# A change to a kernel

A Trainium2 kernel in raw Bass for eight cores. Each change is traced through the code before it is run; then its result is given, and at the end why.

## The inputs

From the reference program:

~~~python
D_MODEL = 1024
BATCH = 8
SEQ = 2048
DEPTH = 1
DEC_BATCH = 128
DEC_SEQ = 8
PAST_LEN = 16384
PAGE_SIZE = 128
D_CONV = D_MODEL
CONV_WIDTH = 3
POOL_WINDOWS = (2, 4, 8, 16)
N_POOL_GROUPS = len(POOL_WINDOWS)
D_POOL = D_MODEL
POOL_GROUP = D_POOL // N_POOL_GROUPS
POOL_BUF = max(POOL_WINDOWS) - 1
D_FF = 4 * D_MODEL
D_IN_ALL = 3 * D_CONV + D_POOL + 2 * D_MODEL
EPS = 1e-6
kernel_name = "gated_conv_pool_hybrid_step"
def setup_inputs(seed: int = 0) -> dict:
    key = jax.random.key(seed)
    ks = jax.random.split(key, 16)
    n = jax.random.normal
    f32 = jnp.float32
    return {
        "x_prompt": n(ks[0], (BATCH, SEQ, D_MODEL), f32),
        "x_sample": n(ks[1], (DEC_BATCH, DEC_SEQ, D_MODEL), f32),
        "state_conv": n(ks[2], (DEPTH, DEC_BATCH, CONV_WIDTH - 1, D_CONV), f32),
        "state_pool": n(ks[3], (DEPTH, DEC_BATCH, POOL_BUF, D_POOL), f32),
        "g_pre_mix": 1.0 + 0.05 * n(ks[4], (DEPTH, D_MODEL), f32),
        "w_in": n(ks[5], (DEPTH, D_MODEL, D_IN_ALL), f32) * D_MODEL ** -0.5,
        "b_gate": 0.1 * n(ks[6], (DEPTH, 2 * D_MODEL), f32),
        "w_conv": n(ks[7], (DEPTH, CONV_WIDTH, D_CONV), f32) * CONV_WIDTH ** -0.5,
        "w_out_conv": n(ks[8], (DEPTH, D_CONV, D_MODEL), f32) * D_CONV ** -0.5,
        "w_pool_group": n(ks[9], (DEPTH, N_POOL_GROUPS, POOL_GROUP, POOL_GROUP), f32) * POOL_GROUP ** -0.5,
        "pool_scale": 1.0 + 0.05 * n(ks[10], (DEPTH, D_POOL), f32),
        "w_o": n(ks[11], (DEPTH, D_MODEL, D_MODEL), f32) * D_MODEL ** -0.5,
        "g_post_mix": 1.0 + 0.05 * n(ks[12], (DEPTH, D_MODEL), f32),
        "g_pre_mlp": 1.0 + 0.05 * n(ks[13], (DEPTH, D_MODEL), f32),
        "w_up": n(ks[14], (DEPTH, D_MODEL, D_FF), f32) * D_MODEL ** -0.5,
        "w_down": n(ks[15], (DEPTH, D_FF, D_MODEL), f32) * D_FF ** -0.5,
        "g_post_mlp": 1.0 + 0.05 * n(jax.random.fold_in(key, 99), (DEPTH, D_MODEL), f32),
    }
~~~

## The kernel

This version passes the check below. Parts that the changes do not touch are left out, as marked.

~~~python
import numpy as np
from contextlib import ExitStack
import concourse.bass as bass
import concourse.mybir as mybir
from concourse.bass_utils import run_bass_kernel_spmd
F32 = mybir.dt.float32
BF16 = mybir.dt.bfloat16
ALU = mybir.AluOpType
AF = mybir.ActivationFunctionType
SZ = {F32: 4, BF16: 2}
D = 1024
KC = 8
DFF = 4096
EPS = 1e-6
NCORES = 8
POOL_W = (2, 4, 8, 16)
def _prod(xs):
    r = 1
    for x in xs:
        r *= int(x)
    return r
class _Op:
    __slots__ = ("eng", "fn", "deps", "signal", "pos", "dma", "name", "sig", "wait_val")
    def __init__(self, eng, fn, name):
        self.eng = eng
        self.fn = fn
        self.deps = set()
        self.signal = True
        self.pos = None
        self.dma = None
        self.name = name
        self.sig = None
        self.wait_val = None
class Prog:
    ENG = ("pe", "act", "dve", "pool", "sp")
    def __init__(self, nc):
        self.nc = nc
        self.engs = {"pe": nc.tensor, "act": nc.scalar, "dve": nc.vector,
                     "pool": nc.gpsimd, "sp": nc.sync}
        self.streams = {e: [] for e in self.ENG}
        self.recs = {}
        self.dma_cnt = {}
        self.out_dmas = []
# ... lines 44 to 81 left out
    def _acc1(self, op, key, lo, hi, p0, p1, is_write):
# ... lines 83 to 99 left out
        self.recs[key] = new
    def add(self, eng, fn, reads=(), writes=(), signal=True, name="", dma=None):
        op = _Op(eng, fn, name)
        op.signal = signal
        op.dma = dma
# ... lines 105 to 111 left out
        return op
    def dma(self, q, out, in_, semkey, name="", is_output=False, deps=(), **kw):
        cnt = self.dma_cnt.get(semkey, 0) + 16
        self.dma_cnt[semkey] = cnt
        op = self.add(q, lambda e: e.dma_start(out=out, in_=in_, **kw), reads=[in_], writes=[out],
                      name=name, dma=(semkey, cnt))
        op.deps.update(deps)
        if is_output:
            self.out_dmas.append(op)
        return op
    def mm(self, out, lhsT, rhs, start, stop, signal=None, chain=False):
        sig = stop if signal is None else signal
        kw = dict(skip_group_check=True) if chain else {}
        return self.add("pe", lambda e: e.matmul(out, lhsT, rhs, start=start, stop=stop, **kw),
                        reads=[lhsT, rhs], writes=[out], signal=sig, name="mm")
    def tr(self, out, in_, ident, signal=True):
        return self.add("pe", lambda e: e.transpose(out, in_, ident), reads=[in_, ident], writes=[out],
                        signal=signal, name="tr")
    def act(self, out, in_, func, bias=None, scale=None, accum_out=None, name="act"):
        kw = {}
        if bias is not None:
            kw["bias"] = bias
        if scale is not None:
            kw["scale"] = scale
        if accum_out is not None:
            kw["accum_out"] = accum_out
        rd = [in_] + [x for x in (bias, scale) if x is not None and not isinstance(x, (int, float))]
        wr = [out] + ([accum_out] if accum_out is not None else [])
        return self.add("act", lambda e: e.activation(out, in_, func, **kw), reads=rd, writes=wr, name=name)
    def tt(self, eng, out, in0, in1, op, name="tt"):
        return self.add(eng, lambda e: e.tensor_tensor(out, in0, in1, op), reads=[in0, in1], writes=[out], name=name)
    def ts(self, eng, out, in0, s1, s2, op0, op1=None, name="ts"):
        rd = [in0] + [x for x in (s1, s2) if x is not None and not isinstance(x, (int, float))]
        if op1 is None:
            return self.add(eng, lambda e: e.tensor_scalar(out, in0, s1, s2, op0), reads=rd, writes=[out], name=name)
        return self.add(eng, lambda e: e.tensor_scalar(out, in0, s1, s2, op0, op1), reads=rd, writes=[out], name=name)
    def stt(self, eng, out, in0, scalar, in1, op0, op1, name="stt"):
        rd = [in0, in1] + ([scalar] if not isinstance(scalar, (int, float)) else [])
        return self.add(eng, lambda e: e.scalar_tensor_tensor(out, in0, scalar, in1, op0, op1),
                        reads=rd, writes=[out], name=name)
    def copy(self, eng, out, in_, name="copy"):
        if eng == "act":
            return self.act(out, in_, AF.Identity, name=name)
        return self.add(eng, lambda e: e.tensor_copy(out, in_), reads=[in_], writes=[out], name=name)
    def memset(self, eng, out, val, name="memset"):
        return self.add(eng, lambda e: e.memset(out, val), writes=[out], name=name)
    def emit(self, stack):
        nc = self.nc
        sems = {}
        for e in ("pe", "act", "dve", "pool"):
            sems[e] = stack.enter_context(nc.semaphore("s_" + e))
        for k in self.dma_cnt:
            sems[("dma", k)] = stack.enter_context(nc.semaphore("d_" + str(k)))
        fin = _Op("sp", None, "final")
        fin.deps = set(self.out_dmas)
# ... lines 167 to 206 left out
                        ins.then_inc(sems[("dma", op.dma[0])], 16)
# ... lines 208 to 224 left out
T = 2176
NP = 2048
NT = 17
TGS = [(0, 512, "p"), (512, 512, "p"), (1024, 512, "p"), (1536, 512, "p"), (2048, 128, "s")]
HTG = [(0, 1), (2, 3, 4)]
HBASE = [0, 1024]
NSEQ = 16
O_H = 0
O_A = 34816
O_PL = O_A + 18432
O_T = O_PL + 9216
O_SPT = O_T + 24832
O_M = O_SPT + 7680
O_S = O_M + 18432
AR_BYTES = 210112
NCH = 33
O_W = 138432
LOW = 8
O_WPG = O_W + NCH * 2048
class Weights:
    def __init__(self, steps, loads):
        first, last = {}, {}
        for s, st in enumerate(steps):
# ... lines 248 to 269 left out
def build_program():
    nc = bass.Bass("TRN2", target_bir_lowering=False)
    P = Prog(nc)
    def din(name, shape):
        return nc.dram_tensor(name, list(shape), F32, kind="ExternalInput").ap()
    def dout(name, shape):
        return nc.dram_tensor(name, list(shape), F32, kind="ExternalOutput").ap()
# ... lines 277 to 298 left out
    x1_d = nc.dram_tensor("x1_d", [NT, 128, D], F32, kind="Internal").ap()
    def xsrc(i):
        return x_p[i * 128:(i + 1) * 128, :] if i < 16 else x_s[:, :]
    def ydst(i):
        return y_p[i * 128:(i + 1) * 128, :] if i < 16 else y_s[:, :]
    stack = ExitStack()
    with stack:
        sb = lambda name, shape, dt: stack.enter_context(nc.sbuf_tensor(name, shape, dt))
        AR = sb("AR", [128, AR_BYTES // 2], BF16)
        IDB = sb("IDB", [128, 128], BF16)
        CS = sb("CS", [128, 72], F32)
        STT_ = sb("STAT", [128, 64], F32)
        ZO = sb("ZO", [128, KC, 2], F32)
        UO = sb("UO", [128, KC, 15], F32)
        SCT = sb("SCT", [128, KC, 32], F32)
        FAC = sb("FAC", [128, 5, 16], F32)
        PS = stack.enter_context(nc.psum_tensor("PS", [128, 8, 512], F32))
        def arv(off, dt, shape):
            return _view(AR, off, dt, shape)
        HH = [arv(O_H, BF16, [KC, 1024]), arv(O_H + 16384, BF16, [KC, 1152])]
        WPG = arv(O_WPG, BF16, [4, 2, 256])
        def hk(k, a, b):
            hf = 0 if a < 1024 else 1
            return HH[hf][:, k, a - HBASE[hf]:b - HBASE[hf]]
        def h_tile(i):
            hf = 0 if i < 8 else 1
            l = i * 128 - HBASE[hf]
            return HH[hf][:, :, l:l + 128]
# ... lines 327 to 330 left out
        def cs(col, n=1):
            return CS[:, col:col + n]
        stat_ctr = [0]
        def stat():
            i = stat_ctr[0] % 63
            stat_ctr[0] += 1
            return STT_[:, i:i + 1]
        clock = [0]
        bank_used = [0] * 8
        def touch(b):
            clock[0] += 1
            bank_used[b] = clock[0]
        def bank():
            b = min((i for i in range(8) if i not in held), key=lambda i: bank_used[i])
            touch(b)
            return b
        held = set()
        def grab():
            b = bank()
            held.add(b)
            return b
        def drop(b):
            held.discard(b)
            touch(b)
        def bank2():
            b = min(range(0, 8, 2), key=lambda i: max(bank_used[i], bank_used[i + 1]))
            touch(b)
            touch(b + 1)
            return b
        def pair(b):
            return bass.AP(PS, b * 512, [[4096, 128], [1, D]])
        ctr = {}
        def rot(key, n):
            i = ctr.get(key, 0) % n
            ctr[key] = ctr.get(key, 0) + 1
            return i
        def rstd_from(ss):
            P.act(ss, ss, AF.Sqrt, bias=cs(C_EPS), scale=1.0 / D, name="sqrt")
            P.add("dve", lambda e: e.reciprocal(ss, ss), reads=[ss], writes=[ss], name="rstd")
            return ss
        def bcast(v):
            return bass.AP(v.tensor, 0, [[0, 128], [1, D]])
        steps = []
        loads = {}
        def step(w, fn):
            steps.append({"w": w, "f": fn})
        XS = [arv(O_M + i * 4096, F32, [D]) for i in range(11)]
        Z = [arv(O_T + i * 4112, F32, [1028]) for i in range(2)]
        ZX = arv(O_SPT, F32, [1028])
        ZSX = [arv(O_T + 8224 + i * 640, F32, [16, 10]) for i in range(2)]
        XV = [arv(O_T + 9504 + i * 2048, F32, [512]) for i in range(2)]
        TCV = [arv(O_T + 13600 + i * 2048, F32, [512]) for i in range(2)]
        XN = [arv(O_T + 17696 + i * 2048, BF16, [D]) for i in range(3)]
        UC = [arv(O_T + i * 2112, F32, [527]) for i in range(3)]
        S1 = [arv(O_T + 6336 + i * 2048, F32, [512]) for i in range(2)]
        S2 = [arv(O_T + 10432 + i * 2048, F32, [512]) for i in range(2)]
        USX = [arv(O_T + 14528 + i * 1472, F32, [16, 23]) for i in range(2)]
        TMPC = arv(O_T + 17472, F32, [16])
        PB = arv(O_T + 17536, F32, [527])
        QB = arv(O_T + 19648, F32, [527])
        PSX = arv(O_T + 21760, F32, [16, 23])
        QSX = arv(O_T + 23232, F32, [16, 23])
        SPT = arv(O_SPT, F32, [KC, 240])
        o = O_S + 5376
        XR_, MT_, HN_ = [], [], []
        XR_.append([arv(o + i * 4096, F32, [D]) for i in range(3)])
        MT_.append([o + 12288, O_S])
        HN_.append([arv(o + 24576 + i * 2048, BF16, [D]) for i in range(5)])
        GPM = arv(o + 16384, F32, [D])
        GPL = arv(o + 20480, F32, [D])
        XR_.append([arv(76992 + i * 4096, F32, [D]) for i in range(3)])
        MT_.append([68800, O_S])
        HN_.append([arv(b_, BF16, [D]) for b_ in (89280, 91328, 72896, 74944)])
        assert o + 24576 + 5 * 2048 <= O_W + LOW * 2048
        def chunk(key, c):
            base = O_W + (W.window[key] + c) * 2048
            return arv(base, BF16, [KC, 128])
        def block(key):
            return arv(O_W + W.window[key] * 2048, BF16, [KC, 512])
        P.dma("act", CS[:, 0:64], consts, "const")
        xload = {}
        def load_x(i, deps=()):
            xload[i] = P.dma("sp", XS[i % 11], xsrc(i), "x%d" % (i % 11), name="xload", deps=deps)
        IDF = arv(O_T + 9504, F32, [128])
        P.memset("pool", IDF, 0.0)
# ... lines 416 to 424 left out
        def late_setup():
            for g, w in enumerate(POOL_W):
                P.ts("dve", FAC[:, g, :], FAC[:, 4, :], float(w), None, ALU.min)
                P.add("dve", lambda e, g=g: e.reciprocal(FAC[:, g, :], FAC[:, g, :]),
                      reads=[FAC[:, g, :]], writes=[FAC[:, g, :]], name="recip")
                P.ts("dve", FAC[:, g, :], FAC[:, g, :], float(w), None, ALU.mult)
                P.ts("dve", cs(C_PS + 2 * g, 2), cs(C_PS + 2 * g, 2), 1.0 / w, None, ALU.mult)
            P.dma("sp", SCT[:, :, :], st_conv, "stc", name="stload")
        def to_hT(src, i, gcol):
            b = bank()
# ... lines 435 to 441 left out
        def x_norm(i, eng="dve"):
            x = XS[i % 11]
            ss = stat()
            P.act(XN[i % 3], x, AF.Square, accum_out=ss, name="sq")
            rstd_from(ss)
            P.ts(eng, XN[i % 3], x, ss, None, ALU.mult, name="xn")
        def x_tr(i):
            to_hT(XN[i % 3], i, C_GM)
# ... lines 450 to 456 left out
        def a_keys(h, j):
            return [("a", h, j, c) for c in range(3)] if h == 0 else [("a", h, j)]
        def a_mm(j, tg, banks, cols=None, cset=(0, 1, 2)):
            h = 0 if tg < 2 else 1
            c0, n, kind = TGS[tg]
            lo, hi = cols or (0, n)
            for c in cset:
                wt = chunk(("a", 0, j, c), 0) if h == 0 else chunk(("a", h, j), c)
                for k in range(KC):
                    P.mm(PS[:, banks[c], lo:hi], wt[:, k, :], hk(k, c0 + lo, c0 + hi), start=(k == 0), stop=(k == KC - 1))
# ... lines 467 to 501 left out
            def f():
                for fn in pre:
                    fn()
                banks = (bank(), bank(), bank())
                a_mm(j, tg, banks)
                a_ew(j, tg, banks)
                for fn in post:
                    fn()
            step(a_keys(0 if tg < 2 else 1, j), f)
        def warm(n):
            b = bank()
            wide = bass.AP(IDB, 0, [[128, 128], [0, 4], [1, 128]])
            for i in range(n):
                P.mm(PS[:, b, :].rearrange("p (a t) -> p a t", t=128), IDB[:, :], wide, start=True, stop=True,
                     signal=(i == n - 1))
# ... lines 517 to 537 left out
        def head2():
            bk = (bank(), bank(), bank())
            a_mm(1, 0, bk)
            x_norm(4, "pool")
            a_ew(1, 0, bk)
            x_norm(5, "pool")
# ... lines 544 to 566 left out
        for n_ in range(9):
            x_at[n_] = (8 + n_,)
        for n_, (j, tg) in enumerate(order):
# ... lines 570 to 585 left out
        def u_unit(j, tg):
# ... lines 587 to 616 left out
            E = 15 + nn
# ... lines 618 to 640 left out
            if kind == "s":
                P.copy("act", SPT[:, j, :].rearrange("p (s t) -> p s t", t=15), uc[:, :, 8:23])
            elif tg in (1, 3):
                P.copy("act", UO[:, j, :], uc[:, 512:527])
        def m_unit(m, tg):
# ... lines 646 to 667 left out
        def phase_b(h):
            tgs = HTG[h]
            for j in range(2):
                for tg in tgs:
                    step([("u", h, 0)], lambda j=j, tg=tg: u_unit(j, tg))
            for g in range(4):
                for mm_ in range(2):
                    m = 2 * g + mm_
                    for tg in tgs:
                        def f(m=m, tg=tg, g=g, mm_=mm_):
                            m_unit(m, tg)
                            if g < 3:
                                u_unit(2 * g + 2 + mm_, tg)
                        step([("m", h, m)] + ([("u", h, g + 1)] if g < 3 else []), f)
        for nh in range(2):
            loads[("o", nh)] = dict(n=4, at=LOW + 4 * nh)
        O_KEYS = [("o", 0), ("o", 1)]
        def s_buf(i):
            v = 0 if i < 8 else 1
            return (XR_[v][i % 3], arv(MT_[v][i % 2], F32, [D]), arv(MT_[v][i % 2], BF16, [D]),
                    HN_[v][i % len(HN_[v])])
        def load_xr(i):
            P.dma("sp", s_buf(i)[0], xsrc(i), "xr%d" % (i % 3), name="xreload")
        s_bank = {}
        x1_store = {}
        def s_mm(i):
            l = i * 128 - HBASE[0 if i < 8 else 1]
            b2 = bank2()
            for nh in range(2):
                wo = block(("o", nh))
                for k in range(KC):
                    P.mm(PS[:, b2 + nh, :], mgT[:, k, l:l + 128], wo[:, k, :], start=(k == 0), stop=(k == KC - 1))
            s_bank[i] = b2
        def s_b1(i):
            b2 = s_bank.pop(i)
            pm = pair(b2)
            ss = stat()
            xr, mt, mtj, hn = s_buf(i)
            P.act(mtj, pm, AF.Square, accum_out=ss, name="sq_mix")
            rstd_from(ss)
            P.stt("dve", mt, pm, ss, GPM, ALU.mult, ALU.mult, name="mixn")
            touch(b2)
            touch(b2 + 1)
            P.tt("pool", xr, mt, xr, ALU.add, name="x1")
        def s_b2(i):
            x1, mt, mtj, hn = s_buf(i)
            x1_store[i] = P.dma("sp", x1_d[i, :, :], x1, "x1s%d" % (i % 3), name="x1store")
            ss = stat()
            P.act(hn, x1, AF.Square, accum_out=ss, name="sq_x1")
            rstd_from(ss)
            P.stt("dve", hn, x1, ss, GPL, ALU.mult, ALU.mult, name="hn")
            if i + 3 < NT and (i >= 8 or i + 3 < 8):
                load_xr(i + 3)
            dst = h_tile(i)
            key = "ts%d" % (i % 6)
            cnt = P.dma_cnt[key] = P.dma_cnt.get(key, 0) + 16
            P.add("sp", lambda e: e.dma_start_transpose(out=dst, in_=hn), reads=[hn], writes=[dst], name="xpose",
                  dma=(key, cnt))
        def b0_first():
            P.dma("sp", SPT[:, :, :], st_pool, "stp", name="stload")
            P.dma("sp", GPM, bcast(g_post_mix), "gpm")
            P.dma("sp", GPL, bcast(g_pre_mlp), "gpl")
            for i in range(3):
                load_xr(i)
        n0 = len(steps)
        phase_b(0)
        f0 = steps[n0]["f"]
        steps[n0]["f"] = lambda: (b0_first(), f0())
        for j in range(8):
            for n_, tg in enumerate(HTG[1]):
                pre, post, w = [], [], a_keys(1, j)
                if n_ == 0:
                    post = [lambda j=j: s_mm(j)]
                    post += [lambda j=j: s_b1(j)]
                    w = w + O_KEYS
                elif n_ == 1:
                    post = [lambda j=j: s_b2(j)]
                a_unit(j, tg, pre, post)
                steps[-1]["w"] = w
        n1 = len(steps)
        phase_b(1)
        n_b = len(steps)
        def b_last():
            P.dma("sp", ncp, ZO[:, :, :], "so0", is_output=True)
            P.dma("sp", npp, UO[:, :, :], "so1", is_output=True)
            P.dma("sp", ncs, SCT[:, :, :], "so2", is_output=True)
            P.dma("sp", nps, SPT[:, :, :], "so3", is_output=True)
        HT = [list(range(0, 8)), list(range(8, 16))]
        SMP = 16
        mlp_loads = {}
        def at_step(s, fn):
            mlp_loads.setdefault(s, []).append(fn)
        O_Y = 100352
        W0, W1, W2, W3 = (144576 + i * 16384 for i in range(4))
        LAY = [
            dict(ts=118784, u=[100352 + i * 2048 for i in range(9)],
                 raw=[171200 + i * 6144 for i in range(3)], a22=[189632 + i * 2048 for i in range(4)],
                 ws=[[197824 + e * 6144 + i * 2048 for i in range(3)] for e in range(2)], s1=None,
                 b=[W0, W2, W1, W3], t1=[116736 + i * 4096 for i in range(4)],
                 cr2=[133120 + i * 2048 for i in range(4)], cl2=[67584 + i * 2048 for i in range(4)]),
            dict(ts=O_Y, u=[W1 + i * 2048 for i in range(8)] + [189632],
                 raw=[W3, W3 + 6144, W0], a22=[W3 + 12288, W3 + 14336, W0 + 6144, W0 + 8192],
                 ws=[[W2 + e * 6144 + i * 2048 for i in range(3)] for e in range(2)], s1=[W0 + 10240, 191680],
                 b=[116736, W1, W3, W2], t1=[W0 + i * 4096 for i in range(4)],
                 cr2=[16384 + i * 2048 for i in range(4)], cl2=[24576 + i * 2048 for i in range(4)]),
        ]
        GPO = arv(0, F32, [D])
        XL = [arv(4096 + i * 4096, F32, [D]) for i in range(2)]
        SMT = arv(12288, F32, [D])
        SA = arv(133120, BF16, [32, 128])
        JUNK = arv(141312, BF16, [D])
        hf2 = [slice(0, 512), slice(512, 1024)]
        def act_at(u, q, n=1):
            v = arv(O_A + (u // 8) * 32768 + q * 8192 + (u % 8) * 1024, BF16, [n * 512])
            return v
        def hq(half, q):
            return HH[half][:, 4 * (q // 2):4 * (q // 2) + 4, (q % 2) * 512:(q % 2) * 512 + 512]
        def ts_at(half, i):
            return arv(LAY[half]["ts"] + i * 4096, BF16, [4, 512])
        T_1, T_2, T_3, T_4 = range(4)
        def h_sums(half):
            t1, t2, t3, t4 = (ts_at(half, i) for i in range(4))
            P.tt("dve", t1, hq(half, 1), hq(half, 0), ALU.subtract, name="hs")
            P.tt("dve", t2, hq(half, 3), t1, ALU.subtract, name="hs")
            P.tt("dve", t3, hq(half, 3), hq(half, 1), ALU.subtract, name="hs")
            P.tt("dve", t4, hq(half, 2), t2, ALU.subtract, name="hs")
        def up_raw(half, b, i):
            L = LAY[half]
            off = L["raw"][b % 3] + i * 2048 if i < 3 else L["a22"][b % 4]
            return arv(off, BF16, [8, 128])
        def up_s(half, b, i):
            L = LAY[half]
            if i == 1:
                return up_raw(half, b, 2) if L["s1"] is None else arv(L["s1"][b % 2], BF16, [8, 128])
            return arv(L["ws"][b % 2][{2: 0, 3: 1, 4: 2}[i]], BF16, [8, 128])
        def load_up(half, b):
            L = LAY[half]
            P.dma("pool", arv(L["raw"][b % 3], BF16, [3072]), w_up3[b], "ur%d" % (b % 3), name="wload")
            P.dma("pool", arv(L["a22"][b % 4], BF16, [1024]), w_up1[b], "ua%d" % (b % 4), name="wload")
        def up_sums(half, b):
            a11, a12, a21, a22 = (up_raw(half, b, i) for i in range(4))
            s1, s2, s3, s4 = (up_s(half, b, i) for i in (1, 2, 3, 4))
            P.tt("dve", s3, a11, a21, ALU.subtract, name="ws")
            P.tt("dve", s1, a21, a22, ALU.add, name="ws")
            P.tt("dve", s2, s1, a11, ALU.subtract, name="ws")
            P.tt("dve", s4, a12, s2, ALU.subtract, name="ws")
        def up_mm(half, b, e, bk, wt, src, start):
            for k in range(4):
                P.mm(PS[:, bk, :], wt[:, 4 * e + k, :], src[:, k, :], start=(start and k == 0),
                     stop=(k == 3), chain=True)
        ub = {}
        def ubuf(half, kind, b, e):
            u = 2 * b + e
            base, n = {"p": (0, 2), "q": (2, 3), "c": (5, 2), "t": (7, 2)}[kind]
            return arv(LAY[half]["u"][base + u % n], F32, [512])
        def relu_sq(eng, dst, x):
            if eng == "act":
                P.act(x, x, AF.Relu, name="relu")
                P.act(dst, x, AF.Square, name="rsq")
            else:
                P.stt(eng, dst, x, 0.0, x, ALU.max, ALU.mult, name="rsq")
        def up_old(half, b, part):
            for e in range(2):
                u = 2 * b + e
                bb = ub[(half, "b", u)]
                if part == 6:
                    up_mm(half, b, e, bb, up_s(half, b, 2), ts_at(half, T_2), False)
                elif part == 7:
                    up_mm(half, b, e, bb, up_s(half, b, 3), ts_at(half, T_3), False)
                else:
                    up_mm(half, b, e, bb, up_raw(half, b, 3), ts_at(half, T_4), False)
            for e in range(2):
                u = 2 * b + e
                bb = ub[(half, "b", u)]
                if part == 6:
                    c = ubuf(half, "c", b, e)
                    P.tt("dve", c, PS[:, bb, :], c, ALU.add, name="C12")
                elif part == 7:
                    q = ubuf(half, "q", b, e)
                    P.tt("dve", q, PS[:, bb, :], q, ALU.add, name="C22")
                else:
                    P.act(ubuf(half, "t", b, e), PS[:, bb, :], AF.Relu, name="C21")
                    drop(bb)
        def up_fin(half, b, part):
            for e in range(2):
                u = 2 * b + e
                if part == 6:
                    relu_sq("act", act_at(u, 2), ubuf(half, "c", b, e))
                elif part == 7:
                    relu_sq("dve", act_at(u, 3), ubuf(half, "q", b, e))
                elif part == 4:
                    t = ubuf(half, "t", b, e)
                    P.tt("pool", act_at(u, 1), t, t, ALU.mult, name="sq21")
                else:
                    relu_sq("dve", act_at(u, 0), ubuf(half, "p", b, e))
        def up_new(half, b, part):
            for e in range(2):
                u = 2 * b + e
                if part == 1:
                    bk = ub[(half, "b", u)] = grab()
                    up_mm(half, b, e, bk, up_raw(half, b, 0), hq(half, 0), True)
                elif part == 5:
                    bk = ub[(half, "c", u)] = grab()
                    up_mm(half, b, e, bk, up_s(half, b, 1), ts_at(half, T_1), True)
                elif part == 2:
                    bk = ub[(half, "a", u)] = grab()
                    up_mm(half, b, e, bk, up_raw(half, b, 1), hq(half, 2), True)
                else:
                    up_mm(half, b, e, ub[(half, "c", u)], up_s(half, b, 4), hq(half, 3), False)
            for e in range(2):
                u = 2 * b + e
                if part == 1:
                    P.copy("act", ubuf(half, "p", b, e), PS[:, ub[(half, "b", u)], :], name="p1")
                elif part == 5:
                    P.copy("act", ubuf(half, "q", b, e), PS[:, ub[(half, "c", u)], :], name="p5")
                elif part == 2:
                    p = ubuf(half, "p", b, e)
                    bk = ub[(half, "a", u)]
                    P.tt("dve", p, PS[:, bk, :], p, ALU.add, name="C11")
                    drop(bk)
                else:
                    bk = ub[(half, "c", u)]
                    P.copy("act", ubuf(half, "c", b, e), PS[:, bk, :], name="p53")
                    drop(bk)
        def up_sample(b):
            bk = bank()
            for fi in range(4):
                e, second = fi // 2, fi % 2
                for k in range(KC):
                    wt = up_raw(1, b, 2 * second + k // 4)
                    P.mm(PS[:, bk, fi * 128:(fi + 1) * 128], wt[:, 4 * e + k % 4, :], hk(k, 2048, 2176),
                         start=(k == 0), stop=(k == KC - 1), signal=(fi == 3 and k == KC - 1))
            t = ubuf(1, "t", b, 0)
            P.act(t, PS[:, bk, :], AF.Relu, name="relu_s")
            touch(bk)
            P.tt("pool", SA[:, 4 * b:4 * b + 4, :], t.rearrange("p (a c) -> p a c", c=128),
                 t.rearrange("p (a c) -> p a c", c=128), ALU.mult, name="sq_s")
        def up_step(half, p, extra=()):
            o, n = (p - 1 if p > 0 else None), (p if p < 8 else None)
            fill = list(extra)
            if o is not None:
                up_old(half, o, 6)
            if n is not None:
                up_new(half, n, 1)
            elif fill:
                fill.pop(0)()
            if o is not None:
                up_fin(half, o, 6)
                up_old(half, o, 7)
                up_fin(half, o, 7)
            if n is not None:
                up_new(half, n, 5)
            elif fill:
                fill.pop(0)()
            if o is not None:
                up_old(half, o, 4)
                up_fin(half, o, 4)
            if n is not None:
                if n + 1 < 8:
                    up_sums(half, n + 1)
                up_new(half, n, 2)
                up_fin(half, n, 2)
                up_new(half, n, 3)
                if half == 1:
                    up_sample(n)
            for fn in fill:
                fn()
        dn = {}
        def bq(half, q, u, n=1):
            return arv(LAY[half]["b"][q] + u * 1024, BF16, [n * 512])
        def y_at(u, n=1):
            return arv(O_Y + u * 1024, BF16, [n * 512])
        def load_dn(half, q, pieces=range(4)):
            for pc in pieces:
                P.dma("pool", bq(half, q, 4 * pc, 4), w_dn[q, pc], "dn%d_%d" % (q, pc), name="wload")
        def load_xl(i):
            P.dma("sp", XL[i % 2], x1_d[i, :, :], "xl%d" % (i % 2), name="x1load", deps=[x1_store[i]])
        def d_mm(bk, lhs, i, rhs, us, start, stop, sig):
            for u in us:
                P.mm(PS[:, bk, :], lhs(u)[:, i * 128:(i + 1) * 128], rhs(u), start=(start and u == us[0]),
                     stop=(stop and u == us[-1]), signal=(sig and u == us[-1]), chain=True)
        A_ = [lambda u, q=q: act_at(u, q) for q in range(4)]
        def d_smp(half, bk, odd, q, pc, start, stop):
            us = range(4 * pc, 4 * pc + 4)
            for u in us:
                P.mm(PS[:, bk, :], SA[:, 2 * u + odd, :], bq(half, q, u), start=(start and u == us[0]),
                     stop=(stop and u == us[-1]), signal=(u == us[-1]))
        def d_p1(half, pc):
            if pc == 0:
                dn["b"] = [grab() for _ in range(4)]
                if half == 1:
                    dn["sl"] = grab()
            us = range(4 * pc, 4 * pc + 4)
            for i in range(4):
                d_mm(dn["b"][i], A_[0], i, lambda u: bq(half, 0, u), us, pc == 0, pc == 3, pc == 3 or i == 3)
            if half == 1:
                d_smp(half, dn["sl"], 0, 0, pc, pc == 0, False)
            if pc == 3:
                for i in range(4):
                    P.copy("act", t1v(half, i, 0), PS[:, dn["b"][i], :], name="p1")
        def t1v(half, i, side=None):
            off = LAY[half]["t1"][i]
            return arv(off, F32, [D]) if side is None else arv(off + side * 2048, F32, [512])
        def a_sum(out_q, in0, in1, op):
            for g in range(2):
                P.tt("dve", out_q(8 * g, 8), in0(8 * g, 8), in1(8 * g, 8), op, name="as")
        def aq(q):
            return lambda u, n: act_at(u, q, n)
        def b_sum(half, out, in0, in1, op, pieces=range(4)):
            for pc in pieces:
                P.tt("dve", bq(half, out, 4 * pc, 4), bq(half, in0, 4 * pc, 4), bq(half, in1, 4 * pc, 4), op, name="bs")
        def out_tile(half, i, x, xl, ydst_):
            ss = stat()
            P.act(JUNK, x, AF.Square, accum_out=ss, name="sq_mlp")
            rstd_from(ss)
            P.stt("dve", x, x, ss, GPO, ALU.mult, ALU.mult, name="mlpn")
            P.tt("pool", x, x, xl, ALU.add, name="y")
            P.dma("sp", ydst_, x, "y%d" % (i % 4), name="ystore", is_output=True)
        def d0(half):
            a_sum(lambda u, n: y_at(u, n), aq(2), aq(3), ALU.add)
            a_sum(aq(2), aq(0), aq(2), ALU.subtract)
            if half == 0:
                P.dma("sp", GPO, bcast(g_post_mlp), "gpo")
            for i in (0, 1) if half == 0 else (SMP, 9):
                load_xl(i)
        def d1(half):
            b_sum(half, 0, 1, 0, ALU.subtract)
            a_sum(aq(0), lambda u, n: y_at(u, n), aq(0), ALU.subtract)
            n = 4 if half == 0 else 3
            dn["a"] = [grab() for _ in range(n)]
            for pc in range(4):
                us = range(4 * pc, 4 * pc + 4)
                if half == 1:
                    d_smp(half, dn["sl"], 1, 2, pc, False, pc == 3)
                    if pc == 3:
                        P.copy("act", SMT[:, hf2[0]], PS[:, dn["sl"], :], name="sl")
                for i in range(n):
                    d_mm(dn["a"][i], A_[1], i, lambda u: bq(half, 2, u), us, pc == 0, pc == 3, pc == 3)
            if half == 1:
                dn["a"].append(dn["sl"])
                d_mm(dn["sl"], A_[1], 3, lambda u: bq(half, 2, u), range(16), True, True, True)
            for i in range(4):
                x = t1v(half, i, 0)
                P.tt("dve", x, PS[:, dn["a"][i], :], x, ALU.add, name="C11")
                drop(dn["a"][i])
        def cr2v(half, i):
            return arv(LAY[half]["cr2"][i], F32, [512])
        def cl2v(half, i):
            return arv(LAY[half]["cl2"][i], F32, [512])
        def d2(half):
            a_sum(aq(1), aq(1), aq(0), ALU.subtract)
            n = 4 if half == 0 else 3
            dn["c"] = [grab() for _ in range(n)]
            if half == 1:
                dn["sr"] = grab()
            for pc in range(4):
                us = range(4 * pc, 4 * pc + 4)
                for i in range(n):
                    d_mm(dn["c"][i], y_at, i, lambda u: bq(half, 0, u), us, pc == 0, pc == 3, pc == 3)
                if half == 1:
                    d_smp(half, dn["sr"], 0, 1, pc, pc == 0, False)
            for i in range(n):
                P.copy("act", cr2v(half, i), PS[:, dn["c"][i], :], name="p5")
        def d3(half):
            b_sum(half, 1, 3, 1, ALU.subtract) if half == 0 else None
            n = 4 if half == 0 else 3
            if half == 0:
                b_sum(half, 0, 3, 0, ALU.subtract)
                b_sum(half, 2, 2, 0, ALU.subtract)
            for pc in range(4):
                us = range(4 * pc, 4 * pc + 4)
                if half == 1:
                    d_smp(half, dn["sr"], 1, 3, pc, False, pc == 3)
                    if pc == 3:
                        P.copy("act", SMT[:, hf2[1]], PS[:, dn["sr"], :], name="sr")
                        drop(dn["sr"])
                for i in range(n):
                    d_mm(dn["c"][i], A_[1], i, lambda u: bq(half, 3, u), us, False, pc == 3, pc == 3)
            for i in range(n):
                P.copy("act", t1v(half, i, 1), PS[:, dn["c"][i], :], name="p53")
                drop(dn["c"][i])
            if half == 1:
                k5, k3 = grab(), grab()
                d_mm(k5, y_at, 3, lambda u: bq(half, 0, u), range(16), True, True, True)
                d_mm(k3, A_[1], 3, lambda u: bq(half, 3, u), range(16), True, True, True)
                P.copy("act", cr2v(half, 3), PS[:, k5, :], name="p5")
                b_sum(half, 0, 3, 0, ALU.subtract)
                x = t1v(half, 3, 1)
                P.tt("dve", x, PS[:, k3, :], cr2v(half, 3), ALU.add, name="p53")
                drop(k5)
                drop(k3)
                b_sum(half, 1, 3, 1, ALU.subtract)
                b_sum(half, 2, 2, 0, ALU.subtract)
                out_tile(half, 0, SMT, XL[0], ydst(SMP))
                load_xl(HT[half][0])
        def d4(half):
            for pc in range(4):
                us = range(4 * pc, 4 * pc + 4)
                for i in range(4):
                    d_mm(dn["b"][i], A_[0], i, lambda u: bq(half, 0, u), us, False, pc == 3, pc == 3)
            for i in range(4):
                x = t1v(half, i, 1)
                P.tt("dve", x, PS[:, dn["b"][i], :], x, ALU.add, name="C12")
            if half == 0:
                h_sums(1)
        def d5(half):
            tl = HT[half]
            for i in range(4):
                d_mm(dn["b"][i], A_[2], i, lambda u: bq(half, 1, u), range(16), False, True, True)
                t = tl[i]
                out_tile(half, i, t1v(half, i), XL[t % 2], ydst(t))
                load_xl(tl[i + 2])
                x = cr2v(half, i)
                P.tt("dve", x, PS[:, dn["b"][i], :], x, ALU.add, name="C22")
                s0 = dn[("s0", i)] = stat()
                P.act(JUNK[:, hf2[0]], x, AF.Square, accum_out=s0, name="sq_r")
                P.ts("dve", s0, s0, 1.0 / D, EPS, ALU.mult, ALU.add, name="s0e")
                P.tt("dve", x, x, GPO[:, hf2[1]], ALU.mult, name="gp1")
            if half == 0:
                up_sums(1, 0)
        def d6(half):
            tl = HT[half]
            for i in range(4):
                bk = dn["b"][i]
                d_mm(bk, A_[3], i, lambda u: bq(half, 2, u), range(16), False, True, True)
                t = tl[4 + i]
                xl = XL[t % 2]
                s0, s1 = dn[("s0", i)], stat()
                xs = [cl2v(half, i), cr2v(half, i)]
                P.act(JUNK[:, hf2[0]], PS[:, bk, :], AF.Square, accum_out=s1, name="sq_l")
                P.act(s1, s1, AF.Sqrt, bias=s0, scale=1.0 / D, name="sqrt_l")
                P.tt("dve", xs[0], PS[:, bk, :], GPO[:, hf2[0]], ALU.mult, name="gp0")
                drop(bk)
                P.add("dve", lambda e, s1=s1: e.reciprocal(s1, s1), reads=[s1], writes=[s1], name="rstd")
                for hh, q in ((0, "sp"), (1, "act" if t == HT[1][-1] else "sp")):
                    P.stt("dve", xs[hh], xs[hh], s1, xl[:, hf2[hh]], ALU.mult, ALU.add, name="yl")
                    P.dma(q, ydst(t)[:, hf2[hh]], xs[hh], "yl%d_%d" % (hh, i), name="ystore", is_output=True)
                if i < 2:
                    load_xl(tl[6 + i])
        tiles2 = list(range(8, NT))
        for n_, i in enumerate(tiles2):
            def fn(n_=n_, i=i):
                if n_ == 0:
                    b_last()
                    for t in range(8, 11):
                        load_xr(t)
                s_mm(i)
                if n_ > 0:
                    s_b2(i - 1)
                s_b1(i)
                if n_ == 6:
                    h_sums(0)
            step(O_KEYS, fn)
        at_step(n_b, lambda: load_up(0, 0))
        at_step(n_b + 2, lambda: load_up(0, 1))
        for half in range(2):
            for p in range(9):
                def fn(half=half, p=p):
                    if half == 0 and p == 0:
                        s_b2(NT - 1)
                        up_sums(0, 0)
                    if p == 8:
                        up_step(half, p, [lambda pc=pc: d_p1(half, pc) for pc in range(4)])
                    else:
                        up_step(half, p)
                s_ = len(steps)
                step([], fn)
                if p + 2 < 8 and (half == 0 or p + 2 >= 2):
                    at_step(s_, lambda half=half, p=p: load_up(half, p + 2))
                if half == 0:
                    if p == 4:
                        at_step(s_, lambda: load_dn(0, 0))
                    if p == 7:
                        at_step(s_, lambda: load_dn(0, 2))
                    if p == 8:
                        at_step(s_, lambda: load_dn(0, 1))
                else:
                    if p == 4:
                        at_step(s_, lambda: load_dn(1, 0))
                    if p == 8:
                        at_step(s_, lambda: load_dn(1, 2))
            for n_, df in enumerate((d0, d1, d2, d3, d4, d5, d6)):
                def fn(df=df, half=half):
                    df(half)
                s_ = len(steps)
                step([], fn)
                if n_ == 0:
                    if half == 0:
                        at_step(s_, lambda: load_dn(0, 3))
                    else:
                        at_step(s_, lambda: (load_dn(1, 1), load_dn(1, 3)))
                if n_ == 4 and half == 0:
                    at_step(s_, lambda: load_up(1, 0))
                    at_step(s_, lambda: load_up(1, 1))
        W = Weights(steps, loads)
        srcs = {}
        for h in range(2):
            for j in range(8):
                srcs[("a", h, j)] = w_a[j]
                srcs[("m", h, j)] = w_m[j]
# ... lines 1168 to 1174 left out
        wl = {}
        def issue(key, deps=()):
            n, c = loads[key]["n"], W.window[key]
            src = srcs[key]
            dst = arv(O_W + c * 2048, BF16, [n, 1024]) if len(src.shape) == 3 else arv(O_W + c * 2048, BF16, [n * 1024])
            wl[key] = P.dma("pool", dst, src, "w%d_%d" % (c, n), name="wload", deps=deps)
        for i in range(4):
            load_x(i)
        pending = []
        def flush(n):
            for key in pending[:n]:
                issue(key)
                if key == ("a", 0, 2, 2):
                    for i in range(4, 8):
                        load_x(i, [wl[("a", 0, 1, 1)]] if i == 4 else ())
            del pending[:n]
        for s, st in enumerate(steps):
            for _, key in W.at.get(s, ()):
                if key in [("a", 0, 1, 2), ("a", 0, 2, 0), ("a", 0, 2, 1), ("a", 0, 2, 2)]:
                    pending.append(key)
                    continue
                deps = ()
                if key == ("a", 0, 0, 0):
                    deps = [xload[0]]
                elif key == ("a", 0, 3, 0):
                    deps = [xload[5]]
                issue(key, deps)
                if key == ("a", 0, 3, 2):
                    for i in range(8, 11):
# ... lines 1204 to 1211 left out
_NC_CACHE = {}
def kernel(**inputs):
# ... lines 1214 to 1221 left out
    xv_, b_, c_, u_, gc_, gp_ = (cols(s) for s in range(6))
# ... lines 1223 to 1252 left out
    R = res.results
# ... lines 1254 to 1262 left out
~~~

## The check

Each version is built for the chip and then run in the instruction-level simulator with its race detector on. The run must end, and the outputs must be finite and agree with the reference within bounds. A version can fail by a data race, a semaphore race, a deadlock, NaN or inf, wrong values, a read of memory that it has not written, or a refusal by the build. The simulator fills memory that was never written with NaN and refuses most reads of bytes that still belong to an earlier tile.

## Change 1, to the kernel above

~~~diff
--- before.py
+++ after.py
@@ -398,7 +398,7 @@
         HN_.append([arv(o + 24576 + i * 2048, BF16, [D]) for i in range(5)])
         GPM = arv(o + 16384, F32, [D])
         GPL = arv(o + 20480, F32, [D])
-        XR_.append([arv(76992 + i * 4096, F32, [D]) for i in range(3)])
+        XR_.append([arv(b_, F32, [D]) for b_ in (143360, 147456, 76992, 81088, 85184, 55296)])
         MT_.append([68800, O_S])
         HN_.append([arv(b_, BF16, [D]) for b_ in (89280, 91328, 72896, 74944)])
         assert o + 24576 + 5 * 2048 <= O_W + LOW * 2048
@@ -684,10 +684,10 @@
         O_KEYS = [("o", 0), ("o", 1)]
         def s_buf(i):
             v = 0 if i < 8 else 1
-            return (XR_[v][i % 3], arv(MT_[v][i % 2], F32, [D]), arv(MT_[v][i % 2], BF16, [D]),
+            return (XR_[v][i % 3 if i < 8 else (i - 8) % 6], arv(MT_[v][i % 2], F32, [D]), arv(MT_[v][i % 2], BF16, [D]),
                     HN_[v][i % len(HN_[v])])
         def load_xr(i):
-            P.dma("sp", s_buf(i)[0], xsrc(i), "xr%d" % (i % 3), name="xreload")
+            P.dma("sp", s_buf(i)[0], xsrc(i), "xr%d" % (i % 6), name="xreload")
         s_bank = {}
         x1_store = {}
         def s_mm(i):
@@ -711,13 +711,14 @@
             P.tt("pool", xr, mt, xr, ALU.add, name="x1")
         def s_b2(i):
             x1, mt, mtj, hn = s_buf(i)
-            x1_store[i] = P.dma("sp", x1_d[i, :, :], x1, "x1s%d" % (i % 3), name="x1store")
+            x1_store[i] = P.dma("sp", x1_d[i, :, :], x1, "x1s%d" % (i % 6), name="x1store")
             ss = stat()
             P.act(hn, x1, AF.Square, accum_out=ss, name="sq_x1")
             rstd_from(ss)
             P.stt("dve", hn, x1, ss, GPL, ALU.mult, ALU.mult, name="hn")
-            if i + 3 < NT and (i >= 8 or i + 3 < 8):
-                load_xr(i + 3)
+            nx = i + 3 if i < 8 else i + 6
+            if (i < 8 and nx < 8) or (i >= 8 and nx < NT):
+                load_xr(nx)
             dst = h_tile(i)
             key = "ts%d" % (i % 6)
             cnt = P.dma_cnt[key] = P.dma_cnt.get(key, 0) + 16
@@ -747,6 +748,14 @@
         n1 = len(steps)
         phase_b(1)
         n_b = len(steps)
+        def after(s, fn):
+            f = steps[s]["f"]
+            steps[s]["f"] = lambda: (f(), fn())
+        def b_tail():
+            b_last()
+            for t in range(8, 13):
+                load_xr(t)
+        after(n_b - 7, b_tail)
         def b_last():
             P.dma("sp", ncp, ZO[:, :, :], "so0", is_output=True)
             P.dma("sp", npp, UO[:, :, :], "so1", is_output=True)
@@ -772,7 +781,8 @@
                  cr2=[16384 + i * 2048 for i in range(4)], cl2=[24576 + i * 2048 for i in range(4)]),
         ]
         GPO = arv(0, F32, [D])
-        XL = [arv(4096 + i * 4096, F32, [D]) for i in range(2)]
+        XLB = dict(enumerate((4096, 8192, 12288, 43008, 47104, 75776, 79872, 38912,
+                              8192, 43008, 47104, 75776, 79872, 34816, 38912, 67584, 4096)))
         SMT = arv(12288, F32, [D])
         SA = arv(133120, BF16, [32, 128])
         JUNK = arv(141312, BF16, [D])
@@ -785,12 +795,13 @@
         def ts_at(half, i):
             return arv(LAY[half]["ts"] + i * 4096, BF16, [4, 512])
         T_1, T_2, T_3, T_4 = range(4)
-        def h_sums(half):
+        def h_sums(half, which=range(4)):
             t1, t2, t3, t4 = (ts_at(half, i) for i in range(4))
-            P.tt("dve", t1, hq(half, 1), hq(half, 0), ALU.subtract, name="hs")
-            P.tt("dve", t2, hq(half, 3), t1, ALU.subtract, name="hs")
-            P.tt("dve", t3, hq(half, 3), hq(half, 1), ALU.subtract, name="hs")
-            P.tt("dve", t4, hq(half, 2), t2, ALU.subtract, name="hs")
+            for o_, a_, b_ in [((t1, hq(half, 1), hq(half, 0)), (t2, hq(half, 3), t1),
+                                (t3, hq(half, 3), hq(half, 1)), (t4, hq(half, 2), t2))[i] for i in which]:
+                P.tt("dve", o_, a_, b_, ALU.subtract, name="hs")
+        for n_, d_ in enumerate((6, 5, 3, 2)):
+            after(n_b - d_, lambda n_=n_: h_sums(0, [n_]))
         def up_raw(half, b, i):
             L = LAY[half]
             off = L["raw"][b % 3] + i * 2048 if i < 3 else L["a22"][b % 4]
@@ -902,7 +913,8 @@
             touch(bk)
             P.tt("pool", SA[:, 4 * b:4 * b + 4, :], t.rearrange("p (a c) -> p a c", c=128),
                  t.rearrange("p (a c) -> p a c", c=128), ALU.mult, name="sq_s")
-        def up_step(half, p, extra=()):
+        def up_step(half, p, extra=(), mid=()):
+            mid = list(mid)
             o, n = (p - 1 if p > 0 else None), (p if p < 8 else None)
             fill = list(extra)
             if o is not None:
@@ -911,6 +923,8 @@
                 up_new(half, n, 1)
             elif fill:
                 fill.pop(0)()
+            if mid:
+                mid.pop(0)()
             if o is not None:
                 up_fin(half, o, 6)
                 up_old(half, o, 7)
@@ -919,6 +933,8 @@
                 up_new(half, n, 5)
             elif fill:
                 fill.pop(0)()
+            if mid:
+                mid.pop(0)()
             if o is not None:
                 up_old(half, o, 4)
                 up_fin(half, o, 4)
@@ -940,8 +956,11 @@
         def load_dn(half, q, pieces=range(4)):
             for pc in pieces:
                 P.dma("pool", bq(half, q, 4 * pc, 4), w_dn[q, pc], "dn%d_%d" % (q, pc), name="wload")
-        def load_xl(i):
-            P.dma("sp", XL[i % 2], x1_d[i, :, :], "xl%d" % (i % 2), name="x1load", deps=[x1_store[i]])
+        def xl_at(i):
+            return arv(XLB[i], F32, [D])
+        def load_xl(*ts):
+            for i in ts:
+                P.dma("sp", xl_at(i), x1_d[i, :, :], "xl%d" % (i % 8), name="x1load", deps=[x1_store[i]])
         def d_mm(bk, lhs, i, rhs, us, start, stop, sig):
             for u in us:
                 P.mm(PS[:, bk, :], lhs(u)[:, i * 128:(i + 1) * 128], rhs(u), start=(start and u == us[0]),
@@ -988,8 +1007,7 @@
             a_sum(aq(2), aq(0), aq(2), ALU.subtract)
             if half == 0:
                 P.dma("sp", GPO, bcast(g_post_mlp), "gpo")
-            for i in (0, 1) if half == 0 else (SMP, 9):
-                load_xl(i)
+            load_xl(*((0, 1, 2) if half == 0 else (SMP, 8)))
         def d1(half):
             b_sum(half, 0, 1, 0, ALU.subtract)
             a_sum(aq(0), lambda u, n: y_at(u, n), aq(0), ALU.subtract)
@@ -1058,9 +1076,9 @@
                 drop(k3)
                 b_sum(half, 1, 3, 1, ALU.subtract)
                 b_sum(half, 2, 2, 0, ALU.subtract)
-                out_tile(half, 0, SMT, XL[0], ydst(SMP))
-                load_xl(HT[half][0])
+                out_tile(half, 0, SMT, xl_at(SMP), ydst(SMP))
         def d4(half):
+            load_xl(*((3, 4, 5, 6) if half == 0 else (9, 10, 11, 12)))
             for pc in range(4):
                 us = range(4 * pc, 4 * pc + 4)
                 for i in range(4):
@@ -1072,11 +1090,11 @@
                 h_sums(1)
         def d5(half):
             tl = HT[half]
+            load_xl(*((7,) if half == 0 else (13, 14, 15)))
             for i in range(4):
                 d_mm(dn["b"][i], A_[2], i, lambda u: bq(half, 1, u), range(16), False, True, True)
                 t = tl[i]
-                out_tile(half, i, t1v(half, i), XL[t % 2], ydst(t))
-                load_xl(tl[i + 2])
+                out_tile(half, i, t1v(half, i), xl_at(t), ydst(t))
                 x = cr2v(half, i)
                 P.tt("dve", x, PS[:, dn["b"][i], :], x, ALU.add, name="C22")
                 s0 = dn[("s0", i)] = stat()
@@ -1091,7 +1109,7 @@
                 bk = dn["b"][i]
                 d_mm(bk, A_[3], i, lambda u: bq(half, 2, u), range(16), False, True, True)
                 t = tl[4 + i]
-                xl = XL[t % 2]
+                xl = xl_at(t)
                 s0, s1 = dn[("s0", i)], stat()
                 xs = [cl2v(half, i), cr2v(half, i)]
                 P.act(JUNK[:, hf2[0]], PS[:, bk, :], AF.Square, accum_out=s1, name="sq_l")
@@ -1102,32 +1120,28 @@
                 for hh, q in ((0, "sp"), (1, "act" if t == HT[1][-1] else "sp")):
                     P.stt("dve", xs[hh], xs[hh], s1, xl[:, hf2[hh]], ALU.mult, ALU.add, name="yl")
                     P.dma(q, ydst(t)[:, hf2[hh]], xs[hh], "yl%d_%d" % (hh, i), name="ystore", is_output=True)
-                if i < 2:
-                    load_xl(tl[6 + i])
         tiles2 = list(range(8, NT))
         for n_, i in enumerate(tiles2):
             def fn(n_=n_, i=i):
                 if n_ == 0:
-                    b_last()
-                    for t in range(8, 11):
-                        load_xr(t)
+                    load_xr(13)
                 s_mm(i)
-                if n_ > 0:
-                    s_b2(i - 1)
                 s_b1(i)
+                if n_ > 1:
+                    s_b2(i - 2)
                 if n_ == 6:
-                    h_sums(0)
+                    up_sums(0, 0)
             step(O_KEYS, fn)
-        at_step(n_b, lambda: load_up(0, 0))
-        at_step(n_b + 2, lambda: load_up(0, 1))
+        at_step(n_b - 2, lambda: load_up(0, 0))
+        at_step(n_b + 1, lambda: load_up(0, 1))
         for half in range(2):
             for p in range(9):
                 def fn(half=half, p=p):
-                    if half == 0 and p == 0:
-                        s_b2(NT - 1)
-                        up_sums(0, 0)
                     if p == 8:
-                        up_step(half, p, [lambda pc=pc: d_p1(half, pc) for pc in range(4)])
+                        up_step(half, p, [lambda pc=pc: d_p1(half, pc) for pc in range(4)],
+                                [lambda: None, lambda: load_dn(1, 1, (0, 1, 2))] if half == 1 else ())
+                    elif half == 0 and p == 0:
+                        up_step(half, p, mid=[lambda: s_b2(NT - 2), lambda: s_b2(NT - 1)])
                     else:
                         up_step(half, p)
                 s_ = len(steps)
@@ -1137,8 +1151,10 @@
                 if half == 0:
                     if p == 4:
                         at_step(s_, lambda: load_dn(0, 0))
+                    if p == 6:
+                        at_step(s_, lambda: load_dn(0, 2, (0, 1)))
                     if p == 7:
-                        at_step(s_, lambda: load_dn(0, 2))
+                        at_step(s_, lambda: load_dn(0, 2, (2, 3)))
                     if p == 8:
                         at_step(s_, lambda: load_dn(0, 1))
                 else:
@@ -1155,7 +1171,7 @@
                     if half == 0:
                         at_step(s_, lambda: load_dn(0, 3))
                     else:
-                        at_step(s_, lambda: (load_dn(1, 1), load_dn(1, 3)))
+                        at_step(s_, lambda: (load_dn(1, 1, (3,)), load_dn(1, 3)))
                 if n_ == 4 and half == 0:
                     at_step(s_, lambda: load_up(1, 0))
                     at_step(s_, lambda: load_up(1, 1))
~~~

### Trace

**Step 1. The hunks, in order.**
- `XR_[1]` goes from 3 buffers at 76992 to 6 scattered ones: 143360, 147456, 76992, 81088, 85184, 55296.
- `s_buf` indexes them by `(i - 8) % 6`. The semaphore keys `xr` and `x1s` become `i % 6`, and the reload distance for the second half becomes 6.
- `after`/`b_tail` move `b_last` and the loads of tiles 8..12 to step n_b-7.
- `XL` becomes `XLB`, one address for each of 17 tiles.
- `h_sums` is split over steps n_b-6, -5, -3, -2.
- `up_step` gains `mid`.
- `load_xl` takes several tiles and uses key `i % 8`. Its calls move to d0, d4 and d5.
- `s_b2` lags by two tiles. `up_sums(0, 0)` moves to n_ = 6. `load_up` is issued earlier.
- `load_dn(0,2)` and `load_dn(1,1)` are split by piece.

**Step 2. Are the second-half XR buffers free?**
The offsets are O_PL = 53248, O_T = 62464, O_SPT = 87296, O_M = 94976, O_S = 113408, o = 118784. GPM is 135168..139264 and GPL is 139264..143360. The `HN_[0]` buffers are 143360..153600 and serve tiles 0..7 only, so 143360 and 147456 reuse bytes that are dead by then. 85184..89280 crosses into SPT. `b_last()` comes first in `b_tail`, so the `nps` store reads SPT before `load_xr(12)` writes there. 55296..59392 lies in O_PL and is loaded only at n_ = 0, after phase B. O_W + 8·2048 = 154816 is above both low buffers. Where the hidden allocator puts late weights is not shown.

**Step 3. Does `b_last` now come before some state write?**
`phase_b(1)` has 6 + 24 = 30 steps, and the six with g = 3 are n_b-6..n_b-1. Step n_b-7 is g = 2, mm_ = 1, tg = 4, which runs the last `u_unit(7, 4)`. `after` runs the tail behind it, so UO and SPT are final. The name `b_last` is bound before any step runs.

**Step 4. `h_sums(0)` early.**
It writes 118784..135168, which holds the old `XR_[0]` and `MT_[0][0]`, dead after tile 7, and stops exactly at GPM. It reads HH[0], complete after tile 7. The order 0, 1, 2, 3 puts t1 before t2 and t2 before t4. No stale operand.

**Step 5. Tile loop by hand.**
- n_ = 0: load 13, s_mm(8), s_b1(8).
- n_ = 1: tile 9.
- n_ = 2: s_b1(10), then s_b2(8), which stores 8 and loads 14 into 143360.
- n_ = 4: s_b2(10) loads 16 into 76992.
- n_ = 8: s_b1(16), s_b2(14).

Tiles 15 and 16 finish in `mid` of up step 0. Their x1 sits at 147456 and 76992, hn at 74944 and 89280. That step writes u buffers 100352..118784 and `act_at` u = 0, 1 with q = 0 at 34816..36864. None of these overlap. s_b2 takes no PSUM bank.

**Step 6. Keys `xr` and `x1s`.**
Load 14 shares key 2 with load 8, but its buffer was read by store 8, which follows the consumers of load 8. Stores 9/15 and 10/16 share keys, and loads 15 and 16 stand between them in the same buffers. Store 5 (key 5, 126976) is awaited by `h_sums` part 2 before store 11. These pairs are separated.

**Step 7. Early weight loads.**
`load_up(0, 0)` writes 171200..177344 and 189632..191680 at n_b-2, while `m` = 7 still runs. Whether its chunk lies there depends on the window allocator, which is left out. This stays open and is not counted.
`load_dn(0, 2, (0, 1))` covers 160960..169152, below raw[0] at 171200, so it is clear. `load_dn(1, 1, (0, 1, 2))` covers 160960..173248, which is u indices 0..5. The second `mid` slot stands after `up_fin(…,7)`, and only t (indices 7, 8, at 175296 and 189632) is used after it. Piece 3 waits for d0. Clear.

**Step 8. XLB addresses.**
q1 activations are 43008..51200 and 75776..83968, and q0 are 34816..43008 and 67584..75776. Tiles 3..6 and 9..12 go into q1 in d4, after the last A_[1] read in d3. Tiles 7 and 13..15 go into q0 in d5, after d4. `cl2` for half 0 is 67584..75776, and no half-0 tile lies there. Tile 2 at 12288 is read in d5(0), before SMT is written in d1(1). The addresses hold.

**Step 9. Key `xl%d` with `i % 8`: can two loads of one key be in flight?**
Half 0 issues tiles 0..7 with keys 0..7, all distinct. In half 1, d0 calls `load_xl(*((0, 1, 2) if half == 0 else (SMP, 8)))`. SMP = 16, and 16 % 8 = 0 while 8 % 8 = 0, so both use `xl0`. The counts are 16 for tile 0, 32 for tile 16 and 48 for tile 8.
The destinations are 4096 and 8192, so no WAR or WAW edge joins them. Their explicit deps are `x1_store[16]` and `x1_store[8]`, both old stores. The earlier readers of 4096 and 8192 are the half-0 `y` adds. Nothing printed makes SP wait for load 16 before it issues load 8.

**Step 10. Is an intermediate value awaited?**
d3(1) runs `out_tile(half, 0, SMT, xl_at(SMP), ydst(SMP))`, whose Pool add reads 4096 and needs load 16, that is `xl0` >= 32. With both in flight, increments of load 8 can supply part of those 16. The Trainium skill's DMA page ("Why a DMA increments its semaphore by 16 and not by 1") describes this case: two DMAs in flight on one semaphore let the wait for the first pass before its data has landed, and queue position does not order completion.
The earlier code loaded (SMP, 9) with keys 0 and 1, and issued tile 8 on key 0 only after the Pool add had consumed XL[0]. That separation is gone.

**Step 11. Is the shared key `y0` a counterexample?**
SMT's store and tile 8's store share `y0` in the earlier version too. There only the final wait needs them, and it wants the total, so no intermediate value is consumed. It does not show that the builder serialises a shared key. `add` and `emit` are partly hidden, and `dma()` as printed only raises the count.

**Step 12. The other `xl` keys.**
Tiles 9..15 reuse keys 1..7 of half 0. Those loads were consumed by Pool or DVE operations that SP waited for before it issued their output stores, so they are ordered.

**Step 13. Weighing.**
Buffer lifetimes check out where visible. The window question in step 7 stays unseen. The one fault the printed lines show is `xl0` carrying loads 16 and 8 at once, with Pool waiting on the middle value. The forecast is that the race detector reports a semaphore race there, unless a hidden part of the builder orders same-key DMAs.

Verdict before the run: it fails with a semaphore race (chance of passing: 24 in 100).

### Result

The version failed with a semaphore race.

~~~text
SemaphoreRace: Pool (I-10181) waits for semaphore $219 d_xl0 >= 32, which can be met by SP (I-10424) (incremented it to 32) and also by SP (I-10426) (incremented it to 48): on hardware the wait may pass after either.
~~~

## Trying a fix

Steps 9 and 10 found this. SP I-10424 is the load of tile 16 (`d_xl0` to 32), SP I-10426 the load of tile 8 (to 48), and Pool I-10181, the wait in front of the add in `out_tile` of `d3(1)`, waits for 32. Tile 16 needs a key apart from tile 8.

~~~diff
--- before.py
+++ after.py
@@ -961,5 +961,5 @@
         def load_xl(*ts):
             for i in ts:
-                P.dma("sp", xl_at(i), x1_d[i, :, :], "xl%d" % (i % 8), name="x1load", deps=[x1_store[i]])
+                P.dma("sp", xl_at(i), x1_d[i, :, :], "xl%d" % (8 if i == SMP else i % 8), name="x1load", deps=[x1_store[i]])
         def d_mm(bk, lhs, i, rhs, us, start, stop, sig):
             for u in us:
~~~

Tile 16 becomes the only load on `xl8`, so its wait is for 16 and nothing else can meet it. Tile 8 takes `xl0` to 32, issued after the store of tile 0 has waited for the add that consumed the first load. One semaphore is added; from $219 the remaining printed keys stay below 256. The early `load_up(0, 0)` over unseen weight windows is the main remaining risk. Chance of passing: 84 in 100.

The patched version passed the check.

The run confirms that giving tile 16 `xl8` closes the race; the patched version was not run on a chip. The patch cures the fault at the cost of one semaphore, adds no order and keeps the two loads of d0(1) free to overlap. The other printed `xl` keys need no mending. The worry about `load_up(0, 0)` rested on the left-out window allocator, and this run shows no fault there.

## Why change 1 failed

The deciding rule is in the Trainium skill's DMA page ("Why a DMA increments its semaphore by 16 and not by 1"): with two DMAs in flight on one semaphore, the wait can pass before the first has landed. Disjoint destinations do not help, since the count does not tell whose bytes arrived.

Before the change, `load_xl(HT[half][0])` stood after `out_tile` in d3 and wrote into the buffer that its add had read, so tile 8's load came after the wait.

By that page a chip could be harmed too: the add may read stale bytes at 4096. How often that would happen is not known, since no run on a chip is shown.

The trace in hindsight. Steps 9 and 10 decided it, and both hold.

Steps 7 and 11 leaned on left-out code. The failing run answers step 11, since the builder does not serialise DMAs of one key. Step 7's doubt about `load_up(0, 0)` at n_b-2 against the `m` weights is settled for the simulator by the patched version, which keeps that line; so is step 2's about late weights. No second fault was claimed, and none showed.

To carry over. When a change moves DMAs earlier or renumbers their semaphore keys by a modulus, list the keys of the DMAs that can be in flight together. Where two share a key and something waits for the earlier one's count, check that the later one is ordered after that wait or after the earlier one's completion. Disjoint buffers do not give that order.
